# A change to a kernel

A Trainium2 kernel in Tile. Each change is traced through the code before it is run; then its result is given, and at the end why.

## The inputs

From the reference program:

~~~python
D_MODEL = 1024
BATCH = 1
SEQ = 512
DEPTH = 1
DEC_BATCH = 8
DEC_SEQ = 1
PAST_LEN = 4096
PAGE_SIZE = 128
M_HEADS = 4
M_HEAD_DIM = 128
M_WIDTH = M_HEADS * M_HEAD_DIM
M_CONV = 4
M_CHUNK = 64
N_HEADS = 8
N_KV_HEADS = 2
N_GROUP = N_HEADS // N_KV_HEADS
N_HEAD_DIM = 64
N_WIDTH = N_HEADS * N_HEAD_DIM
N_KV_WIDTH = 2 * N_KV_HEADS * N_HEAD_DIM
CMP_BLOCK = 32
CMP_STRIDE = 16
SLC_BLOCK = 64
N_SELECT = 16
WINDOW = 512
WIN_QBLOCK = 128
SEL_QBLOCK = 32
ATTN_SCALE = N_HEAD_DIM ** -0.5
REL_BUCKETS = 32
REL_MAX_DIST = 128
PEER_HEADS = 8
PEER_KEYS = 128
PEER_EXPERTS = PEER_KEYS * PEER_KEYS
PEER_QDIM = 256
PEER_TOPK = 16
PEER_TOKEN_BLOCK = 128
DN_ALPHA = (2 * DEPTH) ** 0.25
DN_BETA = (8 * DEPTH) ** -0.25
LN_EPS = 1e-5
NEG = -1e30
FORCE_SCORE = 1e4
IN_WIDTHS = (M_WIDTH, M_WIDTH, M_WIDTH, M_HEADS, M_HEADS, N_WIDTH, N_KV_WIDTH, N_KV_WIDTH, N_KV_WIDTH, 3 * N_HEADS, D_MODEL, D_MODEL)
IN_DIM = sum(IN_WIDTHS)
_first_inputs = setup_inputs
~~~

The reference program's inputs, by name, type and shape:

~~~text
x_prompt: float32 [1, 512, 1024]
x_sample: float32 [8, 1, 1024]
cache_cmp_kv: float32 [1, 320, 128, 2, 2, 64]
cache_slc_kv: float32 [1, 320, 128, 2, 2, 64]
page_table: int32 [8, 32]
state_win_kv: float32 [1, 8, 512, 2, 2, 64]
state_mlstm_C: float32 [1, 8, 4, 128, 128]
state_mlstm_n: float32 [1, 8, 4, 128]
state_mlstm_m: float32 [1, 8, 4]
state_mlstm_conv: float32 [1, 8, 3, 512]
w_in: float32 [1, 1024, 4896]
m_conv_w: float32 [1, 4, 512]
m_conv_b: float32 [1, 512]
m_wq: float32 [1, 4, 128, 128]
m_wk: float32 [1, 4, 128, 128]
m_gate_bias: float32 [1, 2, 4]
m_norm_g: float32 [1, 512]
cmp_pe: float32 [1, 2, 32, 64]
cmp_w1: float32 [1, 2, 2048, 64]
cmp_w2: float32 [1, 2, 64, 64]
rel_bias: float32 [32, 8]
w_up_m: float32 [1, 512, 1024]
w_up_n: float32 [1, 512, 1024]
w_out: float32 [1, 1024, 1024]
ln1_g: float32 [1, 1024]
ln1_b: float32 [1, 1024]
ln2_g: float32 [1, 1024]
ln2_b: float32 [1, 1024]
peer_wq: float32 [1, 1024, 2048]
peer_subkeys: float32 [1, 2, 128, 128]
peer_u: float32 [1, 16384, 1024]
peer_v: float32 [1, 16384, 1024]
~~~

## The kernel

This version passes the check below. Parts that the changes do not touch are left out, as marked.

~~~python
import math
from contextlib import ExitStack
import numpy as np
import concourse.bass as bass
import concourse.tile as tile
from concourse import mybir
F32 = mybir.dt.float32
FR = mybir.dt.float32r
I32 = mybir.dt.int32
U32 = mybir.dt.uint32
AF = mybir.ActivationFunctionType
OP = mybir.AluOpType
AX = mybir.AxisListType
PSUM = bass.MemoryType.PSUM
NT = 4
TP = 512
TS = 8
TA = TP + TS
HT = TA // 2
T0 = 128
TR = TA - T0
NEG = -1e30
NL, NR = 6, 3
# ... lines 24 to 30 stand in the diff
LN_EPS = 1e-5
ALPHA = 2.0 ** 0.25
KSC = 128 ** -0.5
def body(tc, I, O):
    nc = tc.nc
    V, A, T, G, S = nc.vector, nc.scalar, nc.tensor, nc.gpsimd, nc.sync
    def pool(stack, name, bufs=1, side="left"):
        return stack.enter_context(tc.tile_pool(name=name, bufs=bufs, side=side, reuse_waits="tile"))
    es = ExitStack()
    cst = pool(es, "cst")
    sm = pool(es, "sm", 3)
    dr = es.enter_context(tc.tile_pool(name="dr", bufs=1, space=bass.MemoryType.DRAM))
    banks, act = {}, {}
    def psum(stack, name, **n):
        banks.clear()
        banks.update(n, pool=stack.enter_context(tc.tile_pool(name=name, bufs=1, space=PSUM, reuse_waits="tile")))
    def bank(tag):
        return lambda: banks["pool"].tile([128, 512], F32, name=tag, bufs=banks[tag])
    pm, pt, pc, pd, po, ebank = (bank(n) for n in ("pm", "pt", "pc", "pd", "po", "pe"))
    esS = ExitStack()
    psum(esS, "ps", pm=2, po=1, pt=2, pc=1, pd=1, pe=1)
    def copy(i, out, in_, scale=None):
        if i % 2 == 0:
            A.activation(out, in_, AF.Copy, scale=1.0 if scale is None else scale)
        elif scale is None:
            V.tensor_copy(out, in_)
        else:
            V.tensor_scalar(out, in_, scale, None, op0=OP.mult)
    def split(hi, lo, raw, gps=False):
        A.activation(hi, raw, AF.Copy)
        (G if gps else V).tensor_tensor(lo, raw, hi.bitcast(F32), op=OP.subtract)
    def gelu2(out, x, t):
        A.activation(t, x, AF.Square, scale=math.sqrt(0.044715))
        V.scalar_tensor_tensor(t, t, 1.0, x, op0=OP.add, op1=OP.mult)
        A.activation(t, t, AF.Tanh, scale=math.sqrt(2.0 / math.pi))
        V.scalar_tensor_tensor(out, t, 1.0, x, op0=OP.add, op1=OP.mult)
    ct = cst.tile([128, CONST_ARR.shape[1]], F32, name="consts")
    A.dma_start(ct, I["consts"])
    cc = {name: ct[0:p, o:o + n] for name, (p, o, n) in CONSTS.items()}
    ident = cc["ident"]
    ones = cst.tile([128, 128], F32, name="ones")
    V.memset(ones, 1.0)
    nhalf = cst.tile([128, 32], F32, name="nhalf")
    V.memset(nhalf, -0.5)
    gb = cst.tile([4, 2], F32, name="gb")
    A.dma_start(gb, I["gate_bias"])
    cwb = cst.tile([128, 4, 5], F32, name="cwb")
    A.dma_start(cwb, I["conv_wb"])
    esR = ExitStack()
    resA = pool(esR, "resA")
    mT = resA.tile([128, 4, TA], F32, name="mT")
    nT = resA.tile([128, 4, TA], F32, name="nT")
    x0 = resA.tile([128, 1024], F32, name="x0")
    esQ = ExitStack()
    resB = pool(esQ, "resB", 1, "right")
    esM = ExitStack()
    ap_ = pool(esM, "samp", 1, "right")
    qT = resB.tile([128, 4, TA], F32, name="qT")
    gsig = resB.tile([128, 5, 24], F32, name="gsig")
    esB = ExitStack()
    mp = pool(esB, "mp", 1, "right")
    esK = ExitStack()
    kp = pool(esK, "kp", 1, "right")
    esX = ExitStack()
    xp = pool(esX, "xp", 1, "right")
    esA = ExitStack()
    ring = pool(esA, "ring", 2, "right")
    def chunk(src, n=256):
        raw = ring.tile([128, 8, n], F32, name="wraw")
        S.dma_start(raw, src)
        hi = ring.tile([128, 8, n], FR, name="whi")
        lo = ring.tile([128, 8, n], FR, name="wlo")
        split(hi, lo, raw)
        return hi, lo
    turn = [0]
    def feat(w, x, o, m):
        turn[0] += 1
        q = [(pm, pt)[turn[0] % 2]() for a in range(2)]
# ... lines 109 to 114 left out
    def tok(w, x, j):
        turn[0] += 1
        q = (pm, pt)[turn[0] % 2]()
# ... lines 118 to 123 left out
    X = [xp.tile([128, 8, TA], FR, name="x" + n) for n in ("hi", "lo")]
    esT = ExitStack()
    xr = pool(esT, "xr", 4, "right")
    raws = []
    for c in range(0, 8, 2):
        raw = xr.tile([128, 2, TA], F32, name="xraw")
        S.dma_start(raw, I["xT"][:, c:c + 2])
        raws.append(raw)
    for c in range(8):
        split(X[0][:, c], X[1][:, c], raws[c // 2][:, c % 2])
    esT.close()
# ... lines 135 to 147 left out
    def queries1():
        for c in range(2):
            w = chunk(I["w_main"][9 + c])
            for m in range(2):
                for a, q in enumerate(feat(w, X, m * 128, 128)):
                    copy(a, half(qT[:, 2 * c + m], a), q, -0.125)
                yield
    for _ in queries1():
        pass
    w = chunk(I["w_misc"], 88)
    for a, q in enumerate(feat(w, X, 0, 88)):
# ... lines 159 to 161 left out
    q = pt()
# ... lines 163 to 170 left out
    for a in range(2):
        for g in range(2):
            src = qT[g * 64:g * 64 + 64, :, TP:].rearrange("p (k i) b -> p k i b", k=2)
            for k in range(2):
                copy(k, qs[a * 64:a * 64 + 64, :, k, g::2].rearrange("p b i -> p i b"), src[:, k], -1.0)
    q = pd()
# ... lines 177 to 187 left out
    q = pd()
# ... lines 189 to 192 left out
    V.tensor_reduce(g3, t3, axis=AX.X, op=OP.add)
    esT = ExitStack()
    lt = pool(esT, "lt", 2, "right")
# ... lines 196 to 201 left out
    for o, n in ((0, 512), (512, 386)):
        oh = lt.tile([33, 512], F32, name="oh")
        A.dma_start(oh[:, :n], I["oneh_s"][:, o:o + n])
        q = pd()
# ... lines 206 to 211 left out
    ln = lt.tile([8, 640], F32, name="ln", bufs=1)
    for o, n in ((0, 512), (512, 128)):
        oh = lt.tile([33, 512], F32, name="oh")
        A.dma_start(oh[0:33, :n], I["oneh_p"][:, o:o + n])
        q = pd()
# ... lines 217 to 224 left out
    q = pd()
# ... lines 226 to 233 left out
    def project():
        for c in range(2):
            w = chunk(I["w_main"][c])
            for m in range(2):
                for a, q in enumerate(feat(w, X, m * 128, 128)):
                    copy(a, half(uT[:, 2 * c + m, 3:], a), q)
                yield
        for c in range(2):
            w = chunk(I["w_main"][2 + c])
            for j in range(5):
                q = tok(w, X, j)
                copy(j, vt[:q.shape[0], j, 2 * c:2 * c + 2, :128], q.rearrange("p (a b) -> p a b", a=2))
                yield
        for c in range(2):
            w = chunk(I["w_main"][4 + c])
            for j in range(5):
                q = tok(w, X, j)
# ... lines 251 to 254 left out
        for c in range(3):
            w = chunk(I["w_main"][6 + c])
            for j in range(5):
                q = tok(w, X, j)
# ... lines 259 to 266 left out
    def softmax_rows(sc, n):
        mx = sm.tile([64, 1], F32, name="mx1")
        su = sm.tile([64, 1], F32, name="su1")
        V.tensor_reduce(mx, sc[:, :n], axis=AX.X, op=OP.max, negate=True)
# ... lines 271 to 274 left out
    def new_value(acc, sc_col, br, first):
        pb = sm.tile([64, TS], F32, name="pb")
        V.tensor_scalar(pb, cc["maskb"], sc_col, None, op0=OP.mult)
        q = pd()
# ... lines 279 to 281 left out
        T.matmul(acc[:, 0:64], kv[br][0:TS, 4, 128:256], pn, start=first, stop=True, skip_group_check=True)
    def add_out(acc, dst, first=False):
        for k in range(2):
            o = dst[:, :, k]
            p = acc[k * 64:k * 64 + 64, 0:64].rearrange("p (b k g) -> p b k g", b=TS, k=2)[:, :, k]
            if first:
# ... lines 288 to 293 left out
    def compress(bs):
        for b in bs:
            q2 = [pc(), ebank()]
            for g in range(4):
                pg = cw.tile([128, 2048], F32, name="pg", bufs=2).rearrange("p (i a b c d) -> p i a b c d", i=8, a=8, b=2, c=2)
# ... lines 299 to 312 left out
            for c in range(2):
                qv = q2[c].rearrange("p (h n) -> p h n", h=2)
                t0 = cw.tile([64, 512], F32, name="hs", bufs=2).rearrange("p (h n) -> p h n", h=2)
# ... lines 316 to 319 left out
                q = pd()
# ... lines 321 to 330 left out
    def weave(main, *fill):
        due = [0.0] * len(fill)
        for _ in main:
            for i, (g, r) in enumerate(fill):
                due[i] += r
                while due[i] >= 1:
                    due[i] -= 1
                    next(g, 0)
    def chain(*gs):
        for g in gs:
            yield from g
    esT.close()
    for _ in project():
        pass
    esA.close()
    esX.close()
    pcp = pool(esK, "pcp", 1, "right")
    def prompt_compress():
        XT = pcp.tile([128, 2, 2, 256], F32, name="XT")
        for c in range(2):
            q = pt()
# ... lines 352 to 357 left out
        for c in range(2):
            qk = pm()[:, 0:64].rearrange("p (h n) -> p h n", h=2)
# ... lines 360 to 367 left out
            q = pm()
# ... lines 369 to 377 left out
    for _ in prompt_compress():
        pass
    esK.close()
    esC = ExitStack()
    at = pool(esC, "at")
    aw = pool(esC, "aw", 2)
# ... lines 384 to 387 left out
    for br in range(2):
        q = pt()
# ... lines 390 to 394 left out
    esW = ExitStack()
# ... lines 396 to 400 left out
    prf = cw.tile([128, 256], F32, name="hs", bufs=2)
# ... lines 402 to 406 left out
    mr = pool(esB, "mr", 1, "right")
    mw = pool(esB, "mw", 1, "right")
# ... lines 409 to 436 left out
    q = pt()
# ... lines 438 to 458 left out
    q = pt()
# ... lines 460 to 462 left out
    q = pt()
# ... lines 464 to 466 left out
    q = pt()
# ... lines 468 to 474 left out
    def head(h):
        c2 = mw.tile([128, TA], F32, name="c2")
        acc = mw.tile([128, TA], F32, name="acc")
        for part, n, at in ((0, TP, lambda j: uT[:, h, j:j + TP]),
                            (TP, TS, lambda j: cs0[:, h, j] if j < 3 else uT[:, h, 3 + TP:])):
# ... lines 480 to 488 left out
        for w, dst, sc in ((mwq, mq, 0.5), (mwk, mk, 0.5 * KSC)):
            for a in range(2):
                q = pm()
# ... lines 492 to 494 left out
        q = pm()
# ... lines 496 to 498 left out
        q = pt()
# ... lines 500 to 503 left out
        pmb = pm()
        T.matmul(pmb, cc["eye4"][:, h:h + 1].to_broadcast([4, 128]), nM, start=True, stop=True)
        sw = []
        for i in range(4):
# ... lines 508 to 512 left out
            q = pm()
            T.matmul(q[:, :n], mk[:, 128 * i:128 * i + 128], mq[:, 128 * i:TP], start=True, stop=True)
            V.tensor_tensor(D, q[:, :n], D, op=OP.mult)
            sw.append(D)
            yield
        for j in range(4):
            q = pt()
# ... lines 520 to 534 left out
        q = pt()
# ... lines 536 to 549 left out
        q = pt()
# ... lines 551 to 558 left out
        for a in range(2):
            q = pm()
# ... lines 561 to 570 left out
        q = pt()
# ... lines 572 to 592 left out
        q = pt()
        for j in range(5):
# ... lines 595 to 597 left out
            if j == 4:
                copy(h, mT[:, h, 0:TP], q)
                q = pt()
            T.transpose(q[:, (j % 4) * 128:(j % 4) * 128 + m], hh[:m, j], ident[0:m, 0:m])
        V.tensor_copy(mT[:, h, TP:], q[:, 0:TS])
    def heads():
        for h in range(4):
            yield from head(h)
        S.dma_start(O["n_sT"], n0)
    def window():
        sT = wp.tile([128, 4, 64], F32, name="wsT")
        psw = pc()
        def half_window(b, c, name):
            t = wp.tile([128, 512], F32, name=name, bufs=3).rearrange("p (i c) -> p i c", i=4)
# ... lines 612 to 616 left out
        for b in range(TS):
            wk = half_window(b, 0, "kg")
            q = pd()
# ... lines 620 to 622 left out
            KT = wp.tile([128, 512], F32, name="KT", bufs=2)
# ... lines 624 to 628 left out
        q = pd()
        for i in range(4):
            T.transpose(q[0:64, i * 128:(i + 1) * 128], sT[:, i], ident)
        sc = wp.tile([64, 1025], F32, name="sc")[:, 0:513]
# ... lines 633 to 636 left out
        q = pd()
# ... lines 638 to 641 left out
        acc = pc()
# ... lines 643 to 652 left out
    def tail():
        room = cw.tile([128, 2048], F32, name="pg", bufs=2)
        q = pd()
# ... lines 656 to 661 left out
        q = pd()
# ... lines 663 to 669 left out
        V.tensor_reduce(pss, chk.rearrange("p (j c) -> p j c", c=4), axis=AX.X, op=OP.add)
# ... lines 671 to 681 left out
        q = pd()
# ... lines 683 to 685 left out
        acc = pc()
# ... lines 687 to 691 left out
        q = pd()
# ... lines 693 to 696 left out
    for br in range(2):
        kn = ap_.tile([128, TS], F32, name=f"kn{br}")
        q = pd()
        T.transpose(q[:, 0:TS], kv[br + 1][0:TS, 4, 0:128], ident[0:TS, 0:TS])
        V.tensor_copy(kn, q[:, 0:TS])
        q = pd()
# ... lines 703 to 705 left out
        V.tensor_reduce(snew[:, br:br + 1], tn, axis=AX.X, op=OP.add)
        V.tensor_tensor(snew[:, br:br + 1], snew[:, br:br + 1], lines[:, 897:898], op=OP.add)
    def prompt_tiles(js):
        for j in js:
            tk = slice(j * 128, j * 128 + 128)
            nw = 8 * j + 7
            acc = po()
            q = pm()
# ... lines 714 to 721 left out
            V.tensor_reduce(mx, s_, axis=AX.X, op=OP.min)
# ... lines 723 to 725 left out
            V.tensor_reduce(su, s_, axis=AX.X, op=OP.add)
            V.tensor_scalar(su, su, 1e-30, None, op0=OP.max)
            V.reciprocal(su, su)
            V.tensor_tensor(su, su, gsig[:, j, 0:8], op=OP.mult)
            if j == 0:
                V.tensor_scalar(su, su, cc["rowok"], None, op0=OP.mult)
            V.tensor_tensor(s_, s_, su[:, :, None].to_broadcast([128, 8, nw]), op=OP.mult)
            pT = aw.tile([32, 8, 128], F32, name="pTc", bufs=1)
            for a in range(2):
                q = pt()
                for h in range(4):
                    T.transpose(q[0:nw, h * 128:(h + 1) * 128], sc[:, 4 * a + h, 0:nw], ident)
                copy(a, pT[0:nw, 4 * a:4 * a + 4], q[0:nw].rearrange("p (h t) -> p h t", h=4))
            for a in range(2):
                T.matmul(acc[a * 64:a * 64 + 64], vc[0:nw, a], pT[0:nw, 4 * a:4 * a + 4].rearrange("p h t -> p (h t)"),
                         start=True, stop=False, skip_group_check=True)
            yield
            W = 128 * (j + 1)
            for h in range(8):
                b0 = (h % 2) * 64
                a = h // 4
                for br in range(2):
                    q = pm()
                    T.matmul(q[:, :W], qT[b0:b0 + 64, h // 2, tk], Kd[b0:b0 + 64, br, a, :W], start=True, stop=True)
                    sc = aw.tile([128, 512], F32, name="sc", bufs=3)
                    m2 = sm.tile([128, 2], F32, name="m2")
                    V.tensor_tensor_reduce(sc[:, :W], q[:, :W], Bm[:, h, 512 - W:], 1.0, 3e38, OP.add, OP.min, m2[:, 0:1])
                    A.activation(sc[:, :W], sc[:, :W], AF.Exp, bias=m2[:, 0:1], scale=-1.0, accum_out=m2[:, 1:2])
                    V.tensor_scalar(m2[:, 1:2], m2[:, 1:2], 1e-30, None, op0=OP.max)
                    V.reciprocal(m2[:, 1:2], m2[:, 1:2])
                    V.tensor_scalar(sc[:, :W], sc[:, :W], m2[:, 1:2], gsig[:, j, 8 * br + 8 + h:8 * br + 9 + h], op0=OP.mult, op1=OP.mult)
                    q = pt()
                    for i in range(j + 1):
                        T.transpose(q[:, i * 128:(i + 1) * 128], sc[:, i * 128:(i + 1) * 128], ident)
                    pT = aw.tile([128, 512], F32, name="pT")
                    copy(br, pT[:, :W], q[:, :W])
                    for i in range(j + 1):
                        T.matmul(acc[a * 64:a * 64 + 64, (h % 4) * 128:(h % 4) * 128 + 128], kv[br + 1][:, i, 128 + a * 64:192 + a * 64],
                                 pT[:, i * 128:(i + 1) * 128], start=False, stop=br == 1 and i == j, skip_group_check=True)
                    yield
            for a in range(2):
                for b in range(2):
                    copy(b, nT[b * 64:b * 64 + 64, 2 * a:2 * a + 2, tk],
                         acc[a * 64:a * 64 + 64].rearrange("p (i b t) -> p i b t", i=2, b=2)[:, :, b])
            act[f"tile{j}"] = True
    tiles = prompt_tiles(range(4))
# ... lines 772 to 783 stand in the diff
            t = scratch[0:16, at[0] - n:at[0]]
            return t if dtype == F32 else t.bitcast(dtype)
        ptf = small(32)
        pti = small(32, I32)
        t = I["page_table"]
        S.dma_start(pti, bass.AP(tensor=t.tensor, offset=t.offset, ap=[[32, 8], [0, 2], [1, 32]]))
        V.tensor_copy(ptf, pti)
        clf = small(16)
        V.tensor_scalar(clf, self_, 63.0, None, op0=OP.min)
        cli = small(16, I32)
        V.tensor_copy(cli, clf)
        hlf = small(16, I32)
        V.tensor_scalar(hlf, cli, 1, None, op0=OP.bitwise_and)
        V.tensor_scalar(cli, cli, 1, None, op0=OP.logical_shift_right)
        hff = small(16)
        V.tensor_copy(hff, hlf)
        V.tensor_copy(clf, cli)
        eq = small(512).rearrange("p (a b) -> p a b", a=16)
        V.tensor_tensor(eq, clf[:, :, None].to_broadcast([16, 16, 32]), cc["iota"][0:16, None, 0:32].to_broadcast([16, 16, 32]), op=OP.is_equal)
        V.tensor_tensor(eq, eq, ptf[:, None, :].to_broadcast([16, 16, 32]), op=OP.mult)
        row = small(16)
        V.tensor_reduce(row, eq, axis=AX.X, op=OP.add)
        V.tensor_scalar(row, row, 32.0, cc["h16"], op0=OP.mult, op1=OP.add)
        V.scalar_tensor_tensor(row, hff, 8.0, row, op0=OP.mult, op1=OP.add)
        rowx = small(128).rearrange("p (a b) -> p a b", a=16)
        V.tensor_tensor(rowx, row[:, :, None].to_broadcast([16, 16, 8]), cc["iota"][0:16, None, 0:8].to_broadcast([16, 16, 8]), op=OP.add)
        q = pd()
        T.transpose(q[:, 0:16], rowx.rearrange("p s t -> p (s t)"), ident[0:16, 0:16])
        V.tensor_copy(ridx, q[:, 0:16])
    def selected():
        sp = wp
        q = pd()
        T.matmul(q[0:64, 0:16], cc["selGT"], self_, start=True, stop=True)
        e62 = sp.tile([64, 16], F32, name="e62")
        V.tensor_scalar(e62, q[0:64, 0:16], 62.0, None, op0=OP.is_equal)
        sb = sp.tile([64, 8, 16, 8], F32, name="sb")
        dl = sp.tile([64, 64], F32, name="dl")
        V.tensor_scalar(dl, lines[:, 768:832], lines[:, 896:897], None, op0=OP.subtract)
        for t in range(8):
            V.tensor_tensor(sb[:, t], e62[:, :, None].to_broadcast([64, 16, 8]), dl[:, None, t * 8:t * 8 + 8].to_broadcast([64, 16, 8]), op=OP.mult)
        V.tensor_scalar(sb, sb, lines[:, 896:897], None, op0=OP.add)
        V.tensor_copy(sb[:, :, 1], lines[:, 832:896].rearrange("p (t g) -> p t g", t=8))
        V.memset(sb[:, :, 2], NEG)
        psw = pc()
        for bk in range(16):
            b, k = divmod(bk, 2)
            kg = sp.tile([128, 512], F32, name="kg", bufs=3)
# ... lines 831 to 833 left out
            q = pd()
            for i in range(4):
                T.transpose(q[:, i * 128:(i + 1) * 128], kg[:, i * 128:(i + 1) * 128], ident)
            KT = sp.tile([128, 512], F32, name="KT", bufs=2)
# ... lines 838 to 844 left out
        for a in range(2):
            q = pd()
            for i in range(4):
                T.transpose(q[0:64, i * 128:(i + 1) * 128], sT[:, 4 * a + i], ident)
            V.tensor_tensor(sc[:, a * 512:(a + 1) * 512], q[0:64], sb[:, 4 * a:4 * a + 4].rearrange("p t s g -> p (t s g)"), op=OP.add)
# ... lines 850 to 852 left out
        q = pd()
# ... lines 854 to 856 left out
        acc = pc()
        for bk in range(16):
            b, k = divmod(bk, 2)
            vg = sp.tile([128, 512], F32, name="vg", bufs=3)
# ... lines 861 to 868 left out
        acc = pc()
# ... lines 870 to 899 left out
    def choose(pw, s, m, H, ctag="cand"):
# ... lines 901 to 920 left out
        for p, (op, arg) in enumerate(((OP.logical_shift_right, 4), (OP.bitwise_and, 15))):
            V.tensor_scalar(cj[:m, :H], ci[:m, :H], arg, None, op0=op)
            V.tensor_copy(cf[:m, :H], cj[:m, :H])
            V.tensor_tensor(cand[:m, :H], cf[:m, :H, :, None].to_broadcast([m, H, 16, 16]), io, op=OP.is_equal)
            V.tensor_tensor(cand[:m, :H], cand[:m, :H], iif[:m, :H, p, None, :].to_broadcast([m, H, 16, 16]), op=OP.mult)
            V.tensor_reduce(ef[:m, p, :H], cand[:m, :H], axis=AX.X, op=OP.add)
            yield 5.0
        ga = pw.tile([128, 8, 16], F32, name="ga")
        V.tensor_tensor(ga[:m, :H], sc[:m, :H], sc[:m, :H, 0:1].to_broadcast([m, H, 16]), op=OP.subtract)
        A.activation(sc[:m, :H], ga[:m, :H], AF.Exp)
        su = pw.tile([128, 8], F32, name="tsu")
        V.tensor_reduce(su[:m, :H], sc[:m, :H], axis=AX.X, op=OP.add)
        V.reciprocal(su[:m, :H], su[:m, :H])
        V.tensor_tensor(ga[:m, :H], sc[:m, :H], su[:m, :H, None].to_broadcast([m, H, 16]), op=OP.mult)
        return ef, ga
    def ids(ef, ga, m, H, name):
        e2 = resA.tile([128, 16 * H], I32, name="ei" + name)
        g2 = resA.tile([128, 16 * H], F32, name="ga" + name)
        V.scalar_tensor_tensor(ef[:m, 0, :H], ef[:m, 0, :H], 128.0, ef[:m, 1, :H], op0=OP.mult, op1=OP.add)
        V.tensor_copy(e2[:m].rearrange("p (h k) -> p h k", h=H), ef[:m, 0, :H])
        V.tensor_copy(g2[:m].rearrange("p (h k) -> p h k", h=H), ga[:m, :H])
        return e2, g2
    def experts(ei, ga, x, m, n):
        def rows(table, use):
            due = []
            for i in range(n):
                r = ep.tile([128, 1024], F32, name="row", bufs=NR)
                G.indirect_dma_start(out=r[:m], out_offset=None, in_=I[table], in_offset=bass.IndirectOffsetOnAxis(ap=ei[:m, i:i + 1], axis=0))
                due.append((i, r))
                if len(due) == NR:
                    tc.keep_in_program_order(use(*due.pop(0)))
                yield
            for a in due:
                tc.keep_in_program_order(use(*a))
                yield
        at = resA.tile([128, 128], F32, name="at")
        def dot(i, r):
            junk = ep.tile([128, 1024], F32, name="acc")
            return V.scalar_tensor_tensor(junk[:m], r[:m], 1.0, x, op0=OP.mult, op1=OP.mult, accum_out=at[:m, i:i + 1])
        yield from rows("peer_u", dot)
        A.activation(at[:m, :n], at[:m, :n], AF.Gelu_apprx_tanh)
        V.tensor_tensor(at[:m, :n], at[:m, :n], ga[:m, :n], op=OP.mult)
        acc = ep.tile([128, 1024], F32, name="acc")
        def add(i, r):
            if i == 0:
                return V.tensor_scalar(acc[:m], r[:m], at[:m, 0:1], None, op0=OP.mult)
            return V.scalar_tensor_tensor(acc[:m], r[:m], at[:m, i:i + 1], acc[:m], op0=OP.mult, op1=OP.add)
        yield from rows("peer_v", add)
# ... lines 969 to 983 stand in the diff
                    T.matmul(q, x[:, xi, 4 * a + k], w[wi][:, k], start=first and k == 0 and n == 0, stop=last and k == 3 and n == 2)
        def two(name):
            return e1.tile([128, 2, 8, 128], FR, name=name)
        xs = two("ex")
        raw = e1.tile([128, 8, 128], F32, name="emi")
        S.dma_start(raw, I["xT"][:, :, 0:T0])
        split(xs[:, 0], xs[:, 1], raw, True)
        S.dma_start(x0, I["x"][0:T0])
        yield
        th = []
        for c in range(4):
            for i in range(2):
                q = ebank()[:, 0:256]
# ... lines 997 to 1007 stand in the diff
        mi = two("emi")
        for c in range(4):
            t0, t1 = th[2 * c:2 * c + 2]
            for a, w in pieces(I["w_up"][c]):
                q = ebank()[:, 0:256]
                part(q, a, w, mo, True, True)
                V.scalar_tensor_tensor(th[2 * c + a], th[2 * c + a], 1.0, q, op0=OP.add, op1=OP.mult)
                yield
            G.tensor_tensor(t0, t0, t1, op=OP.add)
            q = ebank()
            for m in range(2):
                T.transpose(q[:, m * 128:(m + 1) * 128], t0[:, m * 128:(m + 1) * 128], ident)
            split(mi[:, 0, 2 * c:2 * c + 2], mi[:, 1, 2 * c:2 * c + 2], q[:, 0:256].rearrange("p (m t) -> p m t", m=2))
            yield
        g1 = e1.tile([128, 2, 1024], F32, name="emo")
        for i, n in enumerate(("ln1_g", "ln1_b")):
            S.dma_start(g1[:, i], I[n].partition_broadcast(128))
        for c in range(4):
            q = ebank()[:, 0:256]
            for a, w in pieces(I["w_out"][c]):
                part(q, a, w, mi, a == 0, a == 1)
                yield
            t = x0[:, c * 256:(c + 1) * 256]
            V.scalar_tensor_tensor(t, t, 2 * ALPHA, q, op0=OP.mult, op1=OP.add)
        layer_norm(x0, 128, g1[:, 0], g1[:, 1], 4 * LN_EPS)
        yield
        xs = two("ex")
        for a in range(2):
            q = ebank()
            for k in range(4):
                T.transpose(q[:, k * 128:(k + 1) * 128], x0[:, (4 * a + k) * 128:(4 * a + k + 1) * 128], ident)
            split(xs[:, 0, 4 * a:4 * a + 4], xs[:, 1, 4 * a:4 * a + 4], q.rearrange("p (k n) -> p k n", k=4))
        yield
        qP = e1.tile([128, 16, 128], F32, name="emi")
        skT = e1.tile([128, 2, 128], F32, name="eskT")
        S.dma_start(skT, I["skT"])
        for c in range(8):
            q = ebank()[:, 0:256]
# ... lines 1046 to 1052 stand in the diff
                T.transpose(q[:, m * 128:(m + 1) * 128], t[:, m * 128:(m + 1) * 128], ident)
            copy(c + 1, qP[:, 2 * c:2 * c + 2], q[:, 0:256].rearrange("p (m t) -> p m t", m=2))
        yield
        s = ec.tile([128, 16, 128], F32, name="s")
        for c in range(4):
            q = ebank()
            for i in range(4):
                T.matmul(q[:, i * 128:(i + 1) * 128], qP[:, 4 * c + i], skT[:, i % 2], start=True, stop=True)
            copy(0, s[:, 4 * c:4 * c + 4], q.rearrange("p (i k) -> p i k", i=4))
            yield
        esD.close()
        s0.append(s)
    s0 = []
    def choose0():
        ef, ga = yield from choose(ec, s0[0].rearrange("p (h c) k -> p h c k", c=2), 128, 8, "s")
        todo.append(ids(ef, ga, 128, 8, "0"))
    X, ths = [], []
    esA = ExitStack()
    free = [ebank, pc, pd]
    def fbank():
        free.append(free.pop(0))
        return free[-1]()
    def cut(w, c, halves=False, out=None):
        raw = ring.tile([128, 1024], F32, name="wraw", bufs=3)
        if halves:
            v = lambda t: t.rearrange("p (k n) -> p k n", k=4)
            src = w[:, 4 * c:4 * c + 4]
        else:
            v = lambda t: t.rearrange("p (k n) -> p k n", k=8)
            src = w[c // 2][:, :, c % 2 * 128:c % 2 * 128 + 128]
        S.dma_start(v(raw), src)
        hi, lo = out or [ring.tile([128, 1024], FR, name="w" + x, bufs=3) for x in ("hi", "lo")]
        split(hi, lo, raw)
        return v(hi), v(lo)
    def featR(w, x, ks=range(8)):
        q = fbank()[:, 0:TR]
        for i, k in enumerate(ks):
            for ai, (wi, xi) in enumerate(((0, 0), (0, 1), (1, 0))):
                T.matmul(q, w[wi][:, k], x[xi][:, k], start=i == 0 and ai == 0, stop=i == len(ks) - 1 and ai == 2)
        return q
    def gate(c):
        ths.append([])
        for i in range(2):
            t = ring.tile([128, TR], F32, name=f"th{i}", bufs=NTH)
# ... lines 1097 to 1130 stand in the diff
        acc = yield from experts(*todo[0], x0, 128, 128)
        while "ln2" not in act:
            yield
        finish(0, [acc[:, 0:512], acc[:, 512:]], 128, O["y_p"][0:T0], acc)
        yield
        acc = yield from experts(*todo[1], act["xrep"], 64, 16)
        q = [pc(), pc()]
        for i in range(2):
            T.matmul(q[i][0:TS], cc["maskb"], acc[0:64, i * 512:(i + 1) * 512], start=True, stop=True)
        finish(4, [a[0:TS] for a in q], TS, O["y_s"])
    todo = []
    gen = gathered()
    def samples():
# ... lines 1144 to 1164 stand in the diff
    fbank = pm
    MO = [mf.tile([128, 8, TR], FR, name="mo" + n) for n in ("h", "l")]
    for k in range(8):
        split(MO[0][:, k], MO[1][:, k], (mT[:, k] if k < 4 else nT[:, k - 4])[:, T0:])
    x1 = x1p.tile([128, 4, 1024], F32, name="x1")
    S.dma_start(x1[:, 0:3], I["x"][T0:TP].rearrange("(j p) d -> p j d", p=128))
    S.dma_start(x1[0:TS, 3], I["x"][TP:])
    MI = [mf.tile([128, 8, TR], FR, name="mi" + n) for n in ("h", "l")]
    XN = []
    def up(c):
        w = cut(I["w_up"], c)
        for i in range(2):
            t = ths[c][i]
            V.scalar_tensor_tensor(t, t, 1.0, featR(w, MO, range(4 * i, 4 * i + 4)), op0=OP.add, op1=OP.mult)
        V.tensor_tensor(ths[c][0], ths[c][0], ths[c][1], op=OP.add)
        split(MI[0][:, c], MI[1][:, c], ths[c][0])
        yield
    def rest():
        for c in range(8):
            yield from up(c)
            if c + NTH < 8:
                yield from gate(c + NTH)
        g1, b1 = bcast(mf, "ln1_g"), bcast(mf, "ln1_b")
        XN[:] = [mx_.tile([128, 8, TR], FR, name="x" + n) for n in ("hi", "lo")]
        b6 = mf.tile([128, 4, 2, 6], F32, name="lb")
        def out(j, c, w):
            m = 128 if j < 4 else TS
            q = pm()[:m, :256]
            for k in range(8):
                for ai, (xi, wi) in enumerate(((0, 0), (1, 0), (0, 1))):
                    T.matmul(q, MI[xi][:, k, j * 128 - T0:j * 128 - T0 + m], w[k // 4][wi][:, k % 4],
                             start=k == 0 and ai == 0, stop=k == 7 and ai == 2)
            t = x1[:m, j - 1, c * 256:(c + 1) * 256]
            V.scalar_tensor_tensor(t, t, 2 * ALPHA, q, op0=OP.mult, op1=OP.add)
        for c in range(2):
            w = [cut(I["w_out"][c], a, True) for a in range(2)]
            for j in range(1, 5):
                out(j, c, w)
                yield
        w2 = [cut(I["w_out"][2], a, True) for a in range(2)]
        hold = [mf.tile([128, 8, TR], FR, name="mo" + n).rearrange("p k n -> p (k n)") for n in ("h", "l")]
        w3 = [cut(I["w_out"][3], a, True, [t[:, a * 1024:(a + 1) * 1024] for t in hold]) for a in range(2)]
        for j in range(1, 5):
            m = 128 if j < 4 else TS
            V.bn_stats(b6[:m, j - 1, 0], x1[:m, j - 1, 0:512])
        for j in (4, 1, 2, 3):
            out(j, 2, w2)
            yield
            out(j, 3, w3)
            m = 128 if j < 4 else TS
            x = x1[:m, j - 1]
            V.bn_stats(b6[:m, j - 1, 1], x[:, 512:])
            normed(x, b6[:, j - 1], m, 4 * LN_EPS)
            o = j * 128 - T0
            for a in range(2):
                h = slice(a * 512, a * 512 + 512)
                V.tensor_tensor(x[:, h], x[:, h], g1[:m, h], op=OP.mult)
                V.tensor_tensor(x[:, h], x[:, h], b1[:m, h], op=OP.add)
                q = pt()
                for k in range(4):
# ... lines 1225 to 1231 stand in the diff
    esG = ExitStack()
    qp = pool(esG, "qp", 1, "right")
    qP = qp.tile([128, 16, TR], F32, name="qP")
    skT = qp.tile([128, 2, 128], F32, name="skT")
    S.dma_start(skT, I["skT"])
    def queries():
        for c in range(8):
            for m in range(2):
                copy(m, qP[:, 2 * c + m], featR(cut(I["w_pq"], 2 * c + m), XN))
                yield
    weave(queries(), (gen, RQ))
    esA.close()
    esC = ExitStack()
    pw = pool(esC, "pw")
    def scores(j):
        m = 128 if j < 4 else TS
        s = pw.tile([128, 16, 128], F32, name="s")
        for c in range(4):
            q = pm()
            for i in range(4):
                hp = 4 * c + i
                T.matmul(q[:m, i * 128:(i + 1) * 128], qP[:, hp, j * 128 - T0:j * 128 - T0 + m], skT[:, hp % 2], start=True, stop=True)
            copy(0, s[:m, 4 * c:4 * c + 4], q[:m].rearrange("p (i k) -> p i k", i=4))
        return s
    ND = TP - T0
    gd = dr.tile([16, 128, ND, 8], F32, name="gd")
    ad = dr.tile([NS, 128, ND], F32, name="ad")
    def spread(j, ef, ga):
        kT = []
        for i, t in enumerate((ef[:, 0], ef[:, 1], ga)):
            q = pt()
            T.transpose(q[:, 0:128], t.rearrange("p h k -> p (h k)"), ident)
            d = pw.tile([128, 128], F32, name=f"kT{i}")
            copy(i, d, q[:, 0:128])
            kT.append(d)
        for n0 in range(0, 128, 16):
            st = pw.tile([128, 16, 16, 8], F32, name="st", bufs=2)
            for n1 in range(n0, n0 + 16, 4):
                q = pm()
                a4 = pw.tile([128, 4, 128], F32, name="a4", bufs=2)
                V.tensor_tensor(a4, cc["iota"][:, None, :].to_broadcast([128, 4, 128]),
                                kT[1][:, n1:n1 + 4, None].to_broadcast([128, 4, 128]), op=OP.is_equal)
                for n in range(n1, n1 + 4):
                    b1 = pw.tile([128, 128], F32, name="b1", bufs=8)
                    V.tensor_scalar(b1, cc["iota"], kT[0][:, n:n + 1], kT[2][:, n:n + 1], op0=OP.is_equal, op1=OP.mult)
                    T.matmul(q[:, (n - n1) * 128:(n - n1 + 1) * 128], a4[:, n - n1], b1, start=True, stop=True)
# ... lines 1278 to 1280 left out
            S.dma_start(gd[:, :, j * 128 + n0 - T0:j * 128 + n0 - T0 + 16].rearrange("g p n a -> p g n a"), st)
    def stage_a(i):
        raw = yp.tile([128, 8, 128], F32, name="uraw", bufs=2)
        S.dma_start(raw, I["peer_uT"][i])
        hi = yp.tile([128, 8, 128], FR, name="uhi", bufs=3)
        lo = yp.tile([128, 8, 128], FR, name="ulo", bufs=3)
        split(hi, lo, raw)
        q = pc()
        for k in range(8):
            for n, (w, x) in enumerate(((hi, XN[0]), (hi, XN[1]), (lo, XN[0]))):
                T.matmul(q[:, :ND], w[:, k], x[:, k, 0:ND], start=k == 0 and n == 0, stop=k == 7 and n == 2)
        g = yp.tile([128, ND], F32, name="act", bufs=NL)
# ... lines 1293 to 1297 left out
    def stage_b(i):
# ... lines 1299 to 1302 left out
        raw = bp.tile([128, 1024], F32, name="vraw", bufs=4)
        S.dma_start(raw, I["peer_v"][i * 128:(i + 1) * 128])
        v = [bp.tile([128, 1024], FR, name="v" + x) for x in ("hi", "lo")]
        split(v[0], v[1], raw)
        if i < NS:
            w = bp.tile([128, ND], F32, name="wl", bufs=4)
            S.dma_start(w, ad[i])
        else:
            w = act.pop(i)
        V.tensor_tensor(w, w, act["g"][:, :, i % 8], op=OP.mult)
        W = [bp.tile([128, ND], FR, name="w" + x) for x in ("hi", "lo")]
        split(W[0], W[1], w)
# ... lines 1315 to 1319 left out
    def finish(j, acc, m, out, y=None):
        if y is None:
            y = ep.tile([128, 1024], F32, name="row", bufs=NR)
# ... lines 1323 to 1327 left out
    def pick():
        for j in (4, 1, 2, 3):
            s = scores(j)
            if j < 4:
                ef, ga = yield from choose(pw, s.rearrange("p (h c) k -> p h c k", c=2), 128, 8)
                yield 0.0
                yield from spread(j, ef, ga)
            else:
# ... lines 1336 to 1339 left out
                todo.append(ids(*(yield from choose(pw, s64, 64, 1)), 64, 1, "s"))
    xrep = yp.tile([64, 1024], F32, name="xrep", bufs=1)
    for i in range(2):
        q = pc()
# ... lines 1344 to 1347 left out
    for c in pick():
        us += c
        ug += c
        while ug > CGG:
            ug -= CGG
            next(gen, 0)
# ... lines 1354 to 1357 left out
    esC.close()
    esG.close()
    esB = ExitStack()
# ... lines 1361 to 1363 left out
    accs = [[(pm if 2 * t + h < 4 else pt)() for h in range(2)] for t in range(ND // 128)]
    while na < NS:
# ... lines 1366 to 1368 left out
    for i in range(128):
# ... lines 1370 to 1374 left out
        while us > CG:
            us -= CG
            next(gen, 0)
    for _ in gen:
        pass
    for j in range(1, 4):
        finish(j, accs[j - 1], 128, O["y_p"][j * 128:(j + 1) * 128])
    esB.close()
    esY.close()
    esP.close()
    esE.close()
    esR.close()
    esS.close()
    es.close()
# ... lines 1389 to 1428 left out
def prep(inputs):
# ... lines 1430 to 1433 left out
    d["xT"] = x.T.reshape(8, 128, TA).transpose(1, 0, 2)
# ... lines 1435 to 1466 left out
    pc = i["cache_cmp_kv"][0]
    n = pc.shape[0]
    d["cmp_pool"] = pc.reshape(n, 8, 8, 2, 2, 2, 64).transpose(0, 3, 6, 2, 4, 5, 1).reshape(n, 128, 256)
# ... lines 1470 to 1482 left out
def kernel(**inputs):
    import concourse.bacc as _bacc
    from concourse.bass_utils import run_bass_kernel_spmd as _run
# ... lines 1486 to 1503 left out
~~~

## The check

Each version is built for the chip and then run in the instruction-level simulator with its race detector on. The run must end, and the outputs must be finite and agree with the reference within bounds. A version can fail by a data race, a semaphore race, a deadlock, NaN or inf, wrong values, a read of memory that it has not written, or a refusal by the build. The simulator fills memory that was never written with NaN and refuses most reads of bytes that still belong to an earlier tile. Tile gives a tile its slot at its first write; tiles of one tag take their slots in the order in which the code first writes them, while other ready work may be reordered; a deadlock over slots is found when the kernel is built.

## Change 1, to the kernel above

~~~diff
--- before.py
+++ after.py
@@ -24,7 +24,7 @@
 NS = 120
 CA, CG, CGG = 2.1, 1.1, 3
 R2B, R2T = 2.0, 1.5
-RE, RS, RG, RC = 3, 0.7, 0.1, 0.6
+RS, RG = 1.0, 0.2
 RW, RQ = 1.8, 1.6
 NSP = 4
 NTH = 5
@@ -772,12 +772,12 @@
     cgen = chain(compress(range(TS)), tail())
     weave(heads(), (cgen, R2B), (tiles, R2T))
     weave(cgen, (tiles, R2T / R2B))
-    while "tile0" not in act:
-        next(tiles)
+    for _ in tiles:
+        pass
     esB.close()
     esW.close()
     def rows_of_blocks():
-        scratch = ec.tile([128, 2048], F32, name="s")
+        scratch = wp.tile([64, 8, 16, 8], F32, name="sb").rearrange("p a b c -> p (a b c)")
         at = [0]
         def small(n, dtype=F32):
             at[0] += n
@@ -969,15 +969,10 @@
         return acc
     def early():
         esD = ExitStack()
-        e2 = pool(esD, "e2", 2)
         e1 = pool(esD, "e1")
         def pieces(src):
             for a in range(2):
-                raw = e2.tile([128, 4, 256], F32, name="wraw")
-                S.dma_start(raw, src[:, 4 * a:4 * a + 4])
-                w = [e2.tile([128, 4, 256], FR, name="w" + x) for x in ("hi", "lo")]
-                split(*w, raw)
-                yield a, w
+                yield a, cut(src, a, True)
         def part(q, a, w, x, first, last):
             for k in range(4):
                 for n, (xi, wi) in enumerate(((0, 0), (1, 0), (0, 1))):
@@ -997,11 +992,9 @@
                 for a, w in pieces(I["w_main"][11 + 4 * i + c]):
                     part(q, a, w, xs, a == 0, a == 1)
                     yield
-                t = e2.tile([128, 256], F32, name=f"eth{i}", bufs=4)
+                t = e1.tile([128, 256], F32, name=f"eth{i}", bufs=4)
                 A.activation(t, q, AF.Tanh, scale=0.5)
                 th.append(t)
-        while "tile0" not in act:
-            yield
         mo = two("emo")
         for i, t in enumerate((mT, nT)):
             split(mo[:, 0, 4 * i:4 * i + 4], mo[:, 1, 4 * i:4 * i + 4], t[:, :, 0:T0])
@@ -1046,7 +1039,7 @@
             for a, w in pieces(I["w_pq"][c]):
                 part(q, a, w, xs, a == 0, a == 1)
                 yield
-            t = e2.tile([128, 256], F32, name=f"eth{c % 2}", bufs=4)
+            t = e1.tile([128, 256], F32, name=f"eth{c % 2}", bufs=4)
             copy(c, t, q)
             q = ebank()
             for m in range(2):
@@ -1097,34 +1090,6 @@
             A.activation(t, featR(cut(I["w_main"][11 + 4 * i:15 + 4 * i], c), X), AF.Tanh, scale=0.5)
             ths[c].append(t)
             yield
-    def late():
-        nonlocal ep, mx_, ring
-        yield from early()
-        for _ in tiles:
-            pass
-        esC.close()
-        for _ in sgen:
-            pass
-        ep = pool(esE, "ep")
-        mx_ = pool(esE, "mix")
-        ring = pool(esA, "ringm")
-        X[:] = [mx_.tile([128, 8, TR], FR, name="x" + n) for n in ("hi", "lo")]
-        for c in range(0, 8, 2):
-            raw = ring.tile([128, 1024], F32, name="wraw", bufs=3)[:, 0:2 * TR].rearrange("p (a n) -> p a n", a=2)
-            S.dma_start(raw, I["xT"][:, c:c + 2, T0:])
-            split(X[0][:, c:c + 2], X[1][:, c:c + 2], raw)
-        yield
-        g = chain(*(gate(c) for c in range(NTH)))
-        due = 0
-        for _ in choose0():
-            due += RC
-            if due >= 1:
-                due -= 1
-                next(g, 0)
-            yield
-        yield from g
-    ep = mx_ = None
-    esE = ExitStack()
     def gathered():
         while not todo:
             yield
@@ -1144,21 +1109,34 @@
         rows_of_blocks()
         yield from window()
         yield from selected()
-        esL.close()
+    esC.close()
+    esE = ExitStack()
+    mx_ = pool(esE, "mix")
+    ring = pool(esA, "ringm")
     esK = ExitStack()
-    ec = pool(esK, "ec", 1, "right")
+    ec = pool(esK, "ec")
     esL = ExitStack()
     wp = pool(esL, "wp", 1, "right")
-    first, sgen = late(), samples()
-    weave(tiles, (first, RE), (sgen, RS), (gen, RG))
-    weave(first, (sgen, RS / RE), (gen, RG / RE))
-    esK.close()
+    X[:] = [mx_.tile([128, 8, TR], FR, name="x" + n) for n in ("hi", "lo")]
+    for c in range(0, 8, 2):
+        raw = ring.tile([128, 1024], F32, name="wraw", bufs=3)[:, 0:2 * TR].rearrange("p (a n) -> p a n", a=2)
+        S.dma_start(raw, I["xT"][:, c:c + 2, T0:])
+        split(X[0][:, c:c + 2], X[1][:, c:c + 2], raw)
+    sgen = samples()
+    g = chain(*(gate(c) for c in range(NTH)))
+    weave(early(), (sgen, RS), (g, RG))
+    for _ in sgen:
+        pass
+    for _ in g:
+        pass
+    esL.close()
     esM.close()
     esQ.close()
     esS.close()
     esS = ExitStack()
     psum(esS, "ps2", pm=4, pt=2, pc=2)
     esP = ExitStack()
+    ep = pool(esP, "ep", 1, "right")
     x1p = pool(esP, "x1p", 1, "right")
     esF = ExitStack()
     mf = pool(esF, "mixf", 1, "right")
@@ -1225,7 +1203,8 @@
                     T.transpose(q[:, k * m:(k + 1) * m], x[:, (4 * a + k) * 128:(4 * a + k + 1) * 128], ident[0:m, 0:m])
                 split(XN[0][:, 4 * a:4 * a + 4, o:o + m], XN[1][:, 4 * a:4 * a + 4, o:o + m], q[:, 0:4 * m].rearrange("p (k n) -> p k n", k=4))
             yield
-    weave(rest(), (gen, RW))
+    weave(rest(), (chain(choose0(), gen), RW))
+    esK.close()
     esF.close()
     esY = ExitStack()
     yp = pool(esY, "yp", 2, "right")
~~~

### Trace

1. The diff, in order.
 - Constants: RE and RC go; RS=1.0, RG=0.2.
 - Prompt tiles: `for _ in tiles: pass` drains all four, not just tile0.
 - `rows_of_blocks`: scratch moves from `ec` tag "s" [128,2048] to `wp` tag "sb" [64,1024].
 - `early`: pool `e2` goes. `pieces` uses `cut(src, a, True)` on ring tags wraw/whi/wlo (3 slots each). The `eth` tiles move to `e1`. The tile0 wait goes.
 - `late`, `ep = mx_ = None` and its `esE` go.
 - `samples` loses `esL.close()`. `esC.close()` is hoisted, `mix`, `ringm` and `ec` open on the left, `wp` on the right. X is loaded directly. `weave(early(), (sgen, RS), (g, RG))` runs, then both are drained.
 - `ep` opens on the right in `esP`.
 - `weave(rest(), (chain(choose0(), gen), RW))`, then `esK.close()`.

2. Scratch size and ownership. Column needs: ptf 32, pti 32, clf 16, cli 16, hlf 16, hff 16, eq 512, row 16, rowx 128, in all 784 of 1024. Rows 0:16 lie inside 64. The later "sb" in `selected` has the same tag and shape. Its first write waits for the transpose of `rowx`, which precedes it in the same generator. This is sound.

3. Shapes in `pieces`. With halves, `src = w[:, 4*c:4*c+4]` gives [128,4,256], and `v` views 1024 columns as k=4, n=256. `part` reads `w[wi][:, k]`, 256 wide, from FR tiles written by `split`. Matches the old [128,4,256] tiles.

4. Names. `cut`, `gate` and `two` read `ring`, `X` and `e1` at call time. `ring = pool(esA, "ringm")` and `X[:] = ...` run before `weave(early(), ...)`. `ep` is bound before `gen` first reaches `experts`, because `gen` is not stepped until `rest()`. The dropped `nonlocal` matters no more.

5. Pool stacks. Left: resA, mix, ringm, ec, e1. `esD.close()` takes e1, `esK.close()` takes ec, `esA.close()` takes ringm. Right: resB, ap_, wp, closed as esL, esM, esQ; then ep, x1p, mf. Each close takes the top.

6. Could the shared banks lock? The gates take ebank, pc, pd in rotation and fire at early steps 5, 10, 15, ... A gate on pc may wait for `psw`. Its `th` write then holds back later gates of the same parity, and the pd gate that would block the transposes feeding `psw` comes four gates, or 20 steps, later. The printed selected loops have 16 trips each; their yield lines are partly left out. A blocked gate holds one of three ring slots, and slots come from a free pool, so early still turns over on two. No cycle shows in the printed lines.

7. SBUF during `rest`, for the parts that can be formed: resA about 22,400 bytes; mix 25,088; ring 36,864+15,680=52,544; mf about 58,560; x1p 16,384; ep 16,384. That is 191,360 of about 212,800. `choose0` passes ctag "s", apparently so that cand shares the 8,192-byte slot. About 13,300 bytes remain for constants, sm and the small choose tiles. Their widths are in left-out lines, so the total stays open.

8. How far does the filler run in `rest`? Yields of `rest`: 8 from up, 6 from gates 5 to 7, 8 from w_out pieces 0 and 1, 8 in the last loop, so 30. At RW=1.8 that makes 54 calls (or 53 by rounding). The yield count of `choose` is partly left out. Either choose0 ends within them and the filler is inside `gen`, or it is still inside choose0.

9. Who owns that filler afterwards? The call is `weave(rest(), (chain(choose0(), gen), RW))`. The chain object has no name outside the call. `chain` does `for g in gs: yield from g`. When `weave` returns, its argument tuple and locals die, and the last reference to the suspended chain goes with them. Destroying a suspended Python generator closes it, and a close at `yield from g` is passed to the delegated generator. So `gen` itself is closed, though the name `gen` still refers to it.

10. Does anything save `gen`? Before the change every filler had a living name (`first`, `sgen`, `gen`, `cgen`, `tiles`), and `gen` was passed bare. The new `g` is named and is drained before it could die. Only this chain is anonymous. `gen` cannot have finished in about 54 calls: the first `experts` has 128 rows per table, 256 yields for two tables, and then `while "ln2" not in act` waits for later work. Nothing closes this suspicion.

11. After the close. `weave(queries(), (gen, RQ))` calls `next(g, 0)`, which silently returns 0 on a closed generator. The `next(gen, 0)` calls in the pick and stage loops do the same, and `for _ in gen: pass` ends at once. So `finish(0, ..., O["y_p"][0:T0], acc)` and `finish(4, ..., O["y_s"])` are never traced. The remaining finishes, `for j in range(1, 4)`, write only y_p rows 128 to 511. Rows 0 to 127 of y_p and all of y_s have no writer in the printed code. Partly traced expert rows whose `use` never comes are written and not read, which blocks nobody.

12. The other branch: had the filler stopped inside choose0, choose0 would be closed and `todo` would get its first entry from pick's sample ids, with `m`=64 and 16 columns, used as todo[0] for 128 rows. That also fails, but needs a longer choose than the printed parts suggest.

13. Weighing. The closed generator is certain on every schedule, as it happens while the program is traced. The SBUF sum is tight but unproved, and the bank rotation shows no cycle. The build should accept a program that lacks those stores. The run should end with two output regions never written. Memory never written holds NaN, so the finiteness test is expected to fail first; finite wrong values would need zero-filled outputs.

Verdict before the run: it produces NaN or inf (chance of passing: 6 in 100).

### Result

The version produced NaN or inf.

~~~text
output 0 (1, 512, 1024): relative error nan (under 2e-2 is asked for); farthest at (0, 0, 0): nan for -10.62181568145752; 131072 of 524288 elements are not finite
output 1 (8, 1, 1024): relative error nan (under 2e-2 is asked for); farthest at (0, 0, 0): nan for 3.9046905040740967; 8192 of 8192 elements are not finite
output 2 (1, 1, 512, 2, 2, 64): relative error 4.303e-07 (under 2e-2 is asked for); farthest at (0, 0, 429, 0, 0, 16): 2.0219919681549072 for 2.0219955444335938
output 3 (1, 8, 1, 2, 2, 64): relative error 4.314e-07 (under 2e-2 is asked for); farthest at (0, 4, 0, 0, 0, 20): -2.8988430500030518 for -2.89884090423584
output 4 (1, 1, 512, 2, 2, 64): relative error 4.311e-07 (under 2e-2 is asked for); farthest at (0, 0, 111, 0, 0, 27): 0.33186304569244385 for 0.33186638355255127
output 5 (1, 8, 1, 2, 2, 64): relative error 4.300e-07 (under 2e-2 is asked for); farthest at (0, 2, 0, 0, 1, 10): 1.4744946956634521 for 1.4744926691055298
output 6 (1, 1, 512, 2, 2, 64): relative error 4.320e-07 (under 2e-2 is asked for); farthest at (0, 0, 172, 1, 1, 63): 1.0755082368850708 for 1.0755047798156738
output 7 (1, 8, 512, 2, 2, 64): relative error 1.903e-08 (under 2e-2 is asked for); farthest at (0, 0, 511, 1, 0, 1): 3.344702959060669 for 3.344705104827881
output 8 (1, 1, 4, 128, 128): relative error 3.337e-06 (under 2e-2 is asked for); farthest at (0, 0, 3, 7, 19): 0.26585185527801514 for 0.2658551037311554
output 9 (1, 8, 4, 128, 128): relative error 1.601e-06 (under 2e-2 is asked for); farthest at (0, 2, 3, 42, 25): -0.26373612880706787 for -0.26373833417892456
output 10 (1, 1, 4, 128): relative error 1.517e-06 (under 2e-2 is asked for); farthest at (0, 0, 3, 15): -1.3992854356765747 for -1.3992879390716553
output 11 (1, 8, 4, 128): relative error 1.532e-06 (under 2e-2 is asked for); farthest at (0, 5, 0, 111): 0.18357470631599426 for 0.18357551097869873
[cut]
~~~

## Trying a fix

Steps 9 to 11 found it: the unnamed chain closes `gen`. Output 0's 131072 non-finite elements are 128 x 1024, rows 0:T0; output 1's 8192 are all of y_s. The repair must keep `gen` alive and guarantee `choose0` completes before `esK.close()` frees its pool.

~~~diff
--- before.py
+++ after.py
@@ -1204,5 +1204,9 @@
                 split(XN[0][:, 4 * a:4 * a + 4, o:o + m], XN[1][:, 4 * a:4 * a + 4, o:o + m], q[:, 0:4 * m].rearrange("p (k n) -> p k n", k=4))
             yield
-    weave(rest(), (chain(choose0(), gen), RW))
+    c0 = choose0()
+    fill = chain(c0, gen)
+    weave(rest(), (fill, RW))
+    for _ in c0:
+        pass
     esK.close()
     esF.close()
~~~

The name `fill` holds the suspended chain until `body` ends, so the later direct steps and `for _ in gen` reach both missing `finish` calls. Draining `c0` puts the prompt ids first in `todo`; if it has ended, the loop does nothing. The failing run already built with `ec` and `ep` open together. The risk is the expert work traced only now: the `row` ring's order, `acc` space and late `finish` calls, all much as in the passing kernel. Chance of passing: 85 in 100.

The patched version passed the check.

The run confirms that holding the chain under `fill` brings back both missing `finish` calls; the patched version was not run on a chip. It cures the fault and gives up no part of the change. The `for _ in c0` loop was not tested alone. The failing run had already got past `choose0` inside `weave`, so the loop most likely found nothing left and only guards a longer `choose`. No other printed `weave` takes an unnamed generator that is needed afterwards.

## Why change 1 failed

The rule is Python's, and the printed code shows where it applies. A suspended generator that loses its last reference is closed, and `yield from g` passes the close to the inner generator.

In the passing kernel `gen` was handed to `weave` bare, and `late` ran `choose0` under the name `first`. A chip would be harmed too: the failing program has no instruction that stores those rows, so they would hold whatever was there (not run).

The trace in hindsight. Steps 9 to 11 decided it, and for the real cause. Step 10 is false in "256 yields for two tables": `rows` yields 128 times and then once for each of the 2 entries left in `due`, so 130 per table and 260 in all. The conclusion stands.

Step 8 left open where the filler stopped, since part of `choose` is not printed. The result settles it: had it stopped in `choose0`, `gen` would have survived and met a 16-column `todo[0]`, filled for 64 partitions only and with no `todo[1]` behind it, which does not fit a completed run. The patched version's pass, with all the expert work traced, settles the doubts on SBUF space in step 7 and on a bank cycle in step 6. Step 6 rested partly on left-out lines.

To carry over. When a change wraps a shared generator in a temporary `chain` for a partial consumer such as `weave`, check who still holds the wrapper after the call. If nobody does, and the wrapper is suspended inside the shared generator, that generator is closed, and `next(g, 0)` hides it.
